# Transformer layer with differential and stick-breaking attention heads plus squared-ReLU MLP

A Trainium2 kernel in Tile, and a series of changes to it. Each change is traced through the code, then its result is given.

The kernel streams the weights in chunks of four 128-row blocks through `wpool`, and later also `mlp_w`. Each half chunk becomes one job: ScalarE and VectorE split it into a high part `wh` and a low part `wl`, and TensorE adds three products per block into `ps_acc` banks, and later also `mlp_ps` banks. `run_jobs` lists conversions a few jobs ahead of the matmuls, runs hooks at the start of a job and `after` at its end, and steps generators that carry attention beside the projections. The residual lives in `xt`; the second norm's scale is applied after the squared ReLU, and `finish_tokens` applies the last norm and stores the rows. Dependencies between listed reads and writes, together with the slots of each tag, order the engines.

## The inputs

The reference program's inputs, by name, type and shape:

~~~text
x: float32 [1, 256, 2048]
ln1: float32 [1, 2048]
w_in: float32 [1, 2048, 6144]
lambda_q1: float32 [1, 64]
lambda_k1: float32 [1, 64]
lambda_q2: float32 [1, 64]
lambda_k2: float32 [1, 64]
diff_head_norm: float32 [1, 128]
sb_head_norm: float32 [1, 128]
w_out: float32 [1, 2048, 2048]
ln2: float32 [1, 2048]
w_mlp_in: float32 [1, 2048, 8192]
w_mlp_out: float32 [1, 8192, 2048]
ln_f: float32 [2048]
~~~

## The kernel

This version passes the check below.

~~~python
import math
from collections import deque
from contextlib import ExitStack
import concourse.bass as bass
import concourse.tile as tile
from concourse import mybir
from concourse.masks import make_identity
from concourse._compat import with_exitstack
F32 = mybir.dt.float32
F32R = mybir.dt.float32r
BF16 = mybir.dt.bfloat16
AF = mybir.ActivationFunctionType
ALU = mybir.AluOpType
AX = mybir.AxisListType
PSUM = bass.MemoryType.PSUM
P = 128
S = 256
D = 2048
DFF = 4 * D
NT = S // P
KT = D // P
NB = 512
CK = 4
HK = 2
HG = 4
EPS = 1e-6
TINY = 1e-36
NEG = -1e30
BIG = 2.0 ** 95
FMAX = 3.4028235e38
LN_IN = 2.0 ** -32
LN_OUT = -16.0 * math.log(2.0)
LAM_INIT = 0.8 - 0.6 * math.exp(-0.3 * 0)
W_BUFS = 3
S_BUFS = 4
AHEAD = 3
@with_exitstack
def tile_hybrid_layer(
    ctx: ExitStack,
    tc: tile.TileContext,
    x: bass.AP,
    ln1: bass.AP,
    w_in: bass.AP,
    lambda_q1: bass.AP,
    lambda_k1: bass.AP,
    lambda_q2: bass.AP,
    lambda_k2: bass.AP,
    diff_head_norm: bass.AP,
    sb_head_norm: bass.AP,
    w_out: bass.AP,
    ln2: bass.AP,
    w_mlp_in: bass.AP,
    w_mlp_out: bass.AP,
    ln_f: bass.AP,
    rope: bass.AP,
    out: bass.AP,
):
    nc = tc.nc
    nc.scalar.preload_act_table_set("natural_log_exp_and_others")
    cpool = ctx.enter_context(tc.tile_pool(name="cpool", bufs=1))
    wpool = ctx.enter_context(tc.tile_pool(name="wpool", bufs=W_BUFS))
    spool = ctx.enter_context(tc.tile_pool(name="spool", bufs=S_BUFS))
    apool = ctx.enter_context(tc.tile_pool(name="apool", bufs=16))
    tiny = ctx.enter_context(tc.tile_pool(name="tiny", bufs=4))
    x_v = x[0].rearrange("(t p) c -> p t c", p=P)
    xt = [cpool.tile([P, NT, NB], F32, tag=f"x{nb}", name=f"x{nb}") for nb in range(4)]
    rows1 = cpool.tile([KT, P], F32, name="rows1")
    rows2 = cpool.tile([KT + 2, P], F32, name="rows2")
    lamv = cpool.tile([P, 4, 64], F32, name="lamv")
    rope_t = cpool.tile([P, NT, 2, 16], F32, name="rope_t")
    def small_loads():
        nc.sync.dma_start(rows2[0:KT, :], ln2[0].rearrange("(k p) -> k p", p=P))
        nc.sync.dma_start(rows2[KT:KT + 1, :], diff_head_norm)
        nc.sync.dma_start(rows2[KT + 1:KT + 2, :], sb_head_norm)
        nc.sync.dma_start(rope_t, rope)
        for i, l in enumerate((lambda_q1, lambda_k1, lambda_q2, lambda_k2)):
            nc.sync.dma_start(lamv[:, i, :], l[0].partition_broadcast(P))
    ident = cpool.tile([P, P], F32, name="ident")
    make_identity(nc, ident)
    one_c = cpool.tile([P, 1], F32, name="one_c")
    nc.vector.memset(one_c, 1.0)
    eps_c = cpool.tile([P, 1], F32, name="eps_c")
    nc.vector.memset(eps_c, EPS * LN_IN)
    lnout_c = cpool.tile([P, 1], F32, name="lnout_c")
    nc.vector.memset(lnout_c, LN_OUT)
    three_c = cpool.tile([P, 1], F32, name="three_c")
    nc.vector.memset(three_c, 3.0)
    identb = cpool.tile([P, P], BF16, name="identb")
    nc.gpsimd.tensor_copy(identb, ident)
    negtri = cpool.tile([P, P], F32, name="negtri")
    nc.gpsimd.memset(negtri, -1.0)
    nc.gpsimd.affine_select(out=negtri, in_=negtri, compare_op=ALU.is_ge, fill=0.0,
                            base=0, pattern=[[-1, P]], channel_multiplier=1)
    negone = cpool.tile([P, P], F32, name="negone")
    nc.gpsimd.memset(negone, -1.0)
    dmask = cpool.tile([P, 2 * P], BF16, name="dmask")
    smask = cpool.tile([P, 2 * P], BF16, name="smask")
    nc.gpsimd.memset(dmask, 0.0)
    nc.gpsimd.memset(smask, 0.0)
    for seg in (0, 1):
        sl = dmask[:, seg * P:(seg + 1) * P]
        nc.gpsimd.affine_select(out=sl, in_=sl, compare_op=ALU.is_ge, fill=NEG,
                                base=0, pattern=[[-1, P]], channel_multiplier=1)
        sl = smask[:, seg * P:(seg + 1) * P]
        nc.gpsimd.affine_select(out=sl, in_=sl, compare_op=ALU.is_ge, fill=NEG,
                                base=-1, pattern=[[1, P]], channel_multiplier=-1)
    negtri_r = cpool.tile([P, P], F32R, name="negtri_r")
    nc.vector.tensor_copy(negtri_r, negtri)
    def rsqrt_mean(ss, n, width, name, r, eps=EPS, most=FMAX):
        v = tiny.tile([P, n], F32, tag=f"v{n}", name=f"v_{name}")
        nc.vector.tensor_scalar(v, ss, 1.0 / width, eps, op0=ALU.mult, op1=ALU.add)
        nc.vector.tensor_scalar(v, v, TINY, BIG, op0=ALU.max, op1=ALU.min)
        lv = tiny.tile([P, n], F32, tag=f"lv{n}", name=f"lv_{name}")
        nc.scalar.activation(lv, v, AF.Ln, scale=LN_IN)
        r0 = tiny.tile([P, n], F32, tag=f"r0{n}", name=f"r0_{name}")
        nc.scalar.activation(r0, lv, AF.Exp, scale=-0.5, bias=lnout_c)
        a = tiny.tile([P, n], F32, tag=f"a{n}", name=f"a_{name}")
        nc.vector.scalar_tensor_tensor(a, v, -0.5, r0, op0=ALU.mult, op1=ALU.mult)
        nc.vector.tensor_tensor(a, a, r0, op=ALU.mult)
        nc.vector.scalar_tensor_tensor(a, a, 1.5, r0, op0=ALU.add, op1=ALU.mult)
        nc.vector.scalar_tensor_tensor(r, ss, most, a, op0=ALU.is_le, op1=ALU.mult)
    def split_pair(dst, ps, g, per_kt):
        if per_kt:
            for j in range(HK):
                pj = ps[:, j * S:(j + 1) * S]
                nc.scalar.activation(dst[:, j, 0, :], pj, AF.Copy, scale=g[:, j:j + 1])
                nc.vector.scalar_tensor_tensor(dst[:, j, 1, :], pj, g[:, j:j + 1],
                                               dst[:, j, 0, :].bitcast(F32),
                                               op0=ALU.mult, op1=ALU.subtract)
        else:
            pv = ps.rearrange("p (k s) -> p k s", k=HK)
            nc.scalar.activation(dst[:, :, 0, :], pv, AF.Copy, scale=g)
            nc.vector.scalar_tensor_tensor(dst[:, :, 1, :], pv, g,
                                           dst[:, :, 0, :].bitcast(F32),
                                           op0=ALU.mult, op1=ALU.subtract)
    jobs = []
    chunks = []
    def add_chunk(view, products, after=None, pools=None):
        c = len(chunks)
        chunks.append(view)
        nh = CK // HK
        for h in range(nh):
            jobs.append((c, h, products, after if h == nh - 1 else None, pools))
    wt = {}
    sp = {}
    mlp = {"n": 0}
    state = {"dma": 0, "conv": 0, "job": 0, "ahead": AHEAD}
    def issue_dma():
        c = state["dma"]
        if c < len(chunks):
            pool = mlp["w"] if "w" in mlp and c % 2 else wpool
            t = pool.tile([P, CK, NB], F32, tag="w", name=f"w{c}")
            if c == 0:
                for h in range(2):
                    cs = slice(h * S, (h + 1) * S)
                    nc.sync.dma_start(xt[0][:, :, cs], x_v[:, :, cs])
                    if h == 0:
                        nc.sync.dma_start(rows1, ln1[0].rearrange("(k p) -> k p", p=P))
                    nc.sync.dma_start(t[:, h * HK:(h + 1) * HK, :], chunks[0][:, h * HK:(h + 1) * HK, :])
            else:
                if c < len(xt):
                    nc.sync.dma_start(xt[c], x_v[:, :, c * NB:(c + 1) * NB])
                nc.sync.dma_start(t, chunks[c])
            if c == 1:
                small_loads()
            wt[c] = t
            state["dma"] += 1
    def issue_conv():
        i = state["conv"]
        if i >= len(jobs):
            return
        c, h, _, _, pools = jobs[i]
        state["conv"] += 1
        if c is None:
            return
        w = wt[c][:, h * HK:(h + 1) * HK, :]
        pool = mlp["split"] if "split" in mlp and i % 3 == 2 else spool
        ph, pl = pools or ((pool, "wh"), (pool, "wl"))
        wh = ph[0].tile([P, HK, NB], F32R, tag=ph[1], name=f"wh{i}")
        for j in (range(HK) if i == 0 else (slice(0, HK),)):
            state["wh"] = nc.scalar.copy(wh[:, j], w[:, j])
        wl = pl[0].tile([P, HK, NB], F32R, tag=pl[1], name=f"wl{i}")
        for j in (range(HK) if i == 0 else (slice(0, HK),)):
            state["wl"] = nc.vector.tensor_tensor(wl[:, j], w[:, j], wh[:, j].bitcast(F32), op=ALU.subtract)
        sp[i] = (wh, wl)
        if h == CK // HK - 1:
            del wt[c]
            issue_dma()
    side = deque()
    hooks = {}
    def tick(n=2):
        for task in list(side)[:n]:
            try:
                next(task)
            except StopIteration:
                side.remove(task)
    def run_jobs(upto, nside=2):
        while state["job"] < upto:
            i = state["job"]
            if i in hooks:
                hooks[i]()
            while state["conv"] < min(i + 1 + (state["ahead"] if i >= 6 else 1), len(jobs)):
                issue_conv()
            c, h, products, after, _ = jobs[i]
            products(h, *sp.pop(i, (None, None)))
            if after is not None:
                after()
            tick(nside)
            state["job"] += 1
    def products_acc(get_acc, act, k0, first, last):
        def f(h, wh, wl):
            acc = get_acc()
            for j in range(HK):
                kt = k0 + h * HK + j
                a = act(kt)
                for t in range(NT):
                    st = slice(t * P, (t + 1) * P)
                    s0 = first and h == 0 and j == 0
                    s1 = last and h == CK // HK - 1 and j == HK - 1
                    nc.tensor.matmul(acc[t], a[:, 0, st], wh[:, j, :], start=s0, stop=False)
                    nc.tensor.matmul(acc[t], a[:, 0, st], wl[:, j, :], start=False, stop=False)
                    state["mm"] = nc.tensor.matmul(acc[t], a[:, 1, st], wh[:, j, :], start=False, stop=s1)
        return f
    def products_T(get_acc, act, k0, done):
        def f(h, wh, wl):
            acc = get_acc()
            for i in range(NB // P):
                fs = slice(i * P, (i + 1) * P)
                for j in range(HK):
                    kt = k0 + h * HK + j
                    a = act(kt)
                    nc.tensor.matmul(acc[i], wh[:, j, fs], a.rearrange("p a s -> p (a s)"),
                                     start=kt == 0, stop=False, skip_group_check=True)
                    state["mm"] = nc.tensor.matmul(acc[i][:, S:2 * S], wl[:, j, fs], a[:, 0, :],
                                                   start=False, stop=kt == KT - 1, skip_group_check=True)
                if kt == KT - 1:
                    done(i)
        return f
    xs = [None] * (KT // HK)
    mixT = [None] * (KT // HK)
    def act_xs(kt):
        return xs[kt // HK][:, kt % HK]
    def act_mix(kt):
        return mixT[kt // HK][:, kt % HK]
    ps_acc = ctx.enter_context(tc.tile_pool(name="ps_acc", bufs=4, space=PSUM))
    ps_tp = ctx.enter_context(tc.tile_pool(name="ps_tp", bufs=1, space=PSUM))
    attn = ExitStack()
    ap_ = attn.enter_context(tc.tile_pool(name="attn", bufs=2))
    ps_sc = attn.enter_context(tc.tile_pool(name="ps_sc", bufs=1, space=PSUM))
    ps_o = attn.enter_context(tc.tile_pool(name="ps_o", bufs=1, space=PSUM))
    def norm_columns(rows, n, name):
        gps = ps_sc.tile([P, n], F32, tag="sc", name=f"ps_{name}")
        nc.tensor.transpose(gps, rows, ident[:n, :n])
        g = cpool.tile([P, n], F32, name=name)
        nc.vector.tensor_copy(g, gps)
        return g
    gT = {}
    ghd = cpool.tile([P, 1], F32, name="ghd")
    lamc = cpool.tile([P, 2], F32, name="lamc")
    epsc = cpool.tile([P, 1], F32, name="epsc")
    mostc = cpool.tile([P, 1], F32, name="mostc")
    ss1 = cpool.tile([P, NT, 4], F32, name="ss1")
    rstd1 = cpool.tile([P, NT], F32, name="rstd1")
    rstd_dq = cpool.tile([P, NT], F32, name="rstd_dq")
    rstd_row = {k: cpool.tile([P, S], F32, name=f"rstd_row_{k}") for k in ("sq", "sk")}
    def sumsq(dst, src, name):
        junk = cpool.tile([P, NB], F32, tag="junk", name=f"junk_{name}")
        nc.scalar.activation(junk, src, AF.Square, accum_out=dst)
    def x_columns(nb):
        def f():
            if nb == 0:
                gT[1] = norm_columns(rows1, KT, "g1T")
            for p2 in (2 * nb, 2 * nb + 1):
                pool, tag = ((ps_tp, "tp"), (ps_o, "o"))[p2 % 2]
                tp = pool.tile([P, HK * S], F32, tag=tag, name=f"xtp{p2}")
                for j in range(HK):
                    kt = p2 * HK + j
                    for t in range(NT):
                        nc.tensor.transpose(tp[:, j * S + t * P:j * S + (t + 1) * P],
                                            xt[nb][:, t, (kt % 4) * P:(kt % 4 + 1) * P], ident)
                xs[p2] = apool.tile([P, HK, 2, S], F32R, tag="act", name=f"xs{p2}")
                split_pair(xs[p2], tp, gT[1][:, p2 * HK:(p2 + 1) * HK], True)
        return f
    for nb in range(4):
        hooks[max(0, 2 * nb - 1)] = x_columns(nb)
    def x_norm():
        for nb in range(4):
            for t in range(NT):
                sumsq(ss1[:, t, nb:nb + 1], xt[nb][:, t, :], f"x{nb}{t}")
        ss1t = tiny.tile([P, NT], F32, tag="sst", name="ss1t")
        nc.vector.tensor_reduce(ss1t, ss1, axis=AX.X, op=ALU.add)
        rsqrt_mean(ss1t, NT, D, "rstd1", rstd1)
        nc.vector.tensor_scalar_mul(rstd_dq, rstd1, 64.0 ** -0.5)
        dg = ap_.tile([P, NT, P], F32, tag="on", name="rstd_diag", bufs=1)
        for t in range(NT):
            nc.vector.tensor_scalar_mul(dg[:, t, :], ident, rstd1[:, t:t + 1])
        rp = ps_sc.tile([P, S], F32, tag="sc", name="rstd_row_ps")
        nc.tensor.matmul(rp, negone, dg.rearrange("p t s -> p (t s)"), start=True, stop=True)
        nc.vector.tensor_scalar_mul(rstd_row["sk"], rp, -1.0)
        nc.vector.tensor_scalar_mul(rstd_row["sq"], rp, -(128.0 ** -0.5))
    def parameters():
        g = norm_columns(rows2, KT + 2, "g2T")
        gT[2] = g
        nc.vector.tensor_scalar_mul(ghd, g[:, KT:KT + 1], 1.0 - LAM_INIT)
        lamp = cpool.tile([P, 2, 64], F32, name="lamp")
        nc.vector.tensor_tensor(lamp, lamv[:, 0::2, :], lamv[:, 1::2, :], op=ALU.mult)
        lams = cpool.tile([P, 2], F32, name="lams")
        nc.vector.tensor_reduce(lams, lamp, axis=AX.X, op=ALU.add)
        lame = cpool.tile([P, 2], F32, name="lame")
        nc.scalar.activation(lame, lams, AF.Exp)
        neglam = cpool.tile([P, 1], F32, name="neglam")
        nc.vector.scalar_tensor_tensor(neglam, lame[:, 1:2], -LAM_INIT, lame[:, 0:1],
                                       op0=ALU.add, op1=ALU.subtract)
        size = cpool.tile([P, 1], F32, name="lamsize")
        nc.vector.scalar_tensor_tensor(size, neglam, -1.0, neglam, op0=ALU.mult, op1=ALU.max)
        nc.vector.tensor_scalar_max(size, size, 1.0)
        c = lamc[:, 0:1]
        nc.vector.reciprocal(c, size)
        nc.vector.tensor_tensor(lamc[:, 1:2], neglam, c, op=ALU.mult)
        nc.vector.scalar_tensor_tensor(epsc, c, EPS, c, op0=ALU.mult, op1=ALU.mult)
        nc.vector.scalar_tensor_tensor(mostc, c, FMAX, c, op0=ALU.mult, op1=ALU.mult)
    def x_norm_parameters():
        with ExitStack() as st:
            st.enter_context(tc.issue_after(state["wh"].ins))
            st.enter_context(tc.issue_after(state["wl"].ins))
            st.enter_context(tc.issue_after(state["mm"].ins))
            x_norm()
            parameters()
    hooks[6] = x_norm_parameters
    grp = {}
    def prep_task(kind):
        src = grp[kind, "src"]
        v = src.rearrange("p t (g c) -> p t g c", c=64)
        cs = rope_t[:, :, 0:1, :]
        sn = rope_t[:, :, 1:2, :]
        ro = ap_.tile([P, NT, 8, 16], F32, tag="ro", name=f"ro_{kind}", bufs=1)
        rs = ap_.tile([P, NT, 8, 16], F32, tag="rs", name=f"rs_{kind}", bufs=1)
        for t in range(NT):
            nc.vector.tensor_tensor(ro[:, t, :, 0:8], v[:, t, :, 8:16],
                                    sn[:, t, :, 0:8].broadcast_to([P, 8, 8]), op=ALU.mult)
            nc.vector.tensor_tensor(ro[:, t, :, 8:16], v[:, t, :, 0:8],
                                    sn[:, t, :, 8:16].broadcast_to([P, 8, 8]), op=ALU.mult)
            nc.vector.tensor_tensor(rs[:, t], v[:, t, :, 0:16],
                                    cs[:, t].broadcast_to([P, 8, 16]), op=ALU.mult)
            nc.vector.tensor_tensor(v[:, t, :, 0:16], ro[:, t], rs[:, t], op=ALU.add)
        yield
        dst = ap_.tile([P, HG, S], F32, tag="qkT", name=f"T_{kind}", bufs=4)
        for hp in range(HG // 2):
            tp = ps_tp.tile([P, 2 * S], F32, tag="tp", name=f"tp_{kind}_{hp}")
            for hh in range(2):
                h = hp * 2 + hh
                for t in range(NT):
                    nc.tensor.transpose(tp[:, hh * S + t * P:hh * S + (t + 1) * P],
                                        src[:, t, h * P:(h + 1) * P], ident)
            yield
            nc.vector.tensor_copy(dst[:, hp * 2:hp * 2 + 2, :],
                                  tp.rearrange("p (h s) -> p h s", h=2))
        grp[kind] = dst
    def finish_pair(o, g, kt2, name, **norm):
        ov = o.rearrange("p (g c) -> p g c", c=P)
        sq = ap_.tile([P, 4, P], F32, tag="sq", name=f"sq_{name}", bufs=1)
        nc.scalar.activation(sq, ov, AF.Square)
        ss = tiny.tile([P, 4], F32, tag="hss", name=f"hss_{name}")
        nc.vector.tensor_reduce(ss, sq, axis=AX.X, op=ALU.add)
        r = tiny.tile([P, 4], F32, tag="hr", name=f"hr_{name}")
        rsqrt_mean(ss, 4, P, name, r, **norm)
        on = ap_.tile([P, 4, P], F32, tag="on", name=f"on_{name}", bufs=1)
        nc.vector.tensor_tensor(on, ov, r.unsqueeze(2).broadcast_to([P, 4, P]), op=ALU.mult)
        yield
        tp = ps_tp.tile([P, 2 * S], F32, tag="tp", name=f"mtp_{name}")
        for i in range(4):
            nc.tensor.transpose(tp[:, i * P:(i + 1) * P], on[:, i, :], ident)
        yield
        mixT[kt2] = apool.tile([P, HK, 2, S], F32R, tag="act", name=f"mixT{kt2}")
        split_pair(mixT[kt2], tp, g, False)
    def diff_task(gi):
        while f"dk{gi}" not in grp:
            yield
        qT, kT, v = grp[f"dq{gi}"], grp[f"dk{gi}"], grp[f"dv{gi}", "src"]
        for h in range(HG):
            nm = f"d{gi}{h}"
            sc = ps_sc.tile([P, 2, 512], F32, tag="sc", name=f"sc_{nm}")
            for m in range(2):
                dm = slice(m * 64, (m + 1) * 64)
                nc.tensor.matmul(sc[:, m, P:3 * P], identb, dmask, start=True, stop=False,
                                 skip_group_check=True)
                nc.tensor.matmul(sc[:, m, 0:S], qT[dm, h, P:S], kT[dm, h, 0:S],
                                 start=False, stop=False, skip_group_check=True)
                nc.tensor.matmul(sc[:, m, S:S + P], qT[dm, h, 0:P], kT[dm, h, 0:P],
                                 start=False, stop=True, skip_group_check=True)
            yield
            nm4 = tiny.tile([P, 2, 2], F32, tag="nmax", name=f"nmax_{nm}")
            nc.vector.tensor_reduce(nm4[:, 1, :], sc[:, :, 0:S], axis=AX.X, op=ALU.max, negate=True)
            nc.vector.tensor_reduce(nm4[:, 0, :], sc[:, :, S:S + P], axis=AX.X, op=ALU.max, negate=True)
            e = ap_.tile([P, 2, 3 * P], F32, tag="e", name=f"e_{nm}", bufs=3)
            es = tiny.tile([P, 2, 2], F32, tag="es", name=f"es_{nm}")
            segs = {1: slice(0, S), 0: slice(S, S + P)}
            for qt in (1, 0):
                for m in range(2):
                    nc.scalar.activation(e[:, m, segs[qt]], sc[:, m, segs[qt]], AF.Exp,
                                         bias=nm4[:, qt, m:m + 1],
                                         accum_out=es[:, qt, m:m + 1])
            er = tiny.tile([P, 2, 2], F32, tag="er", name=f"er_{nm}")
            nc.vector.reciprocal(er, es)
            nc.vector.tensor_tensor(er, er, lamc.unsqueeze(1).broadcast_to([P, 2, 2]), op=ALU.mult)
            w = e[:, 0, :]
            for qt in (1, 0):
                s = segs[qt]
                nc.vector.tensor_scalar_mul(e[:, 1, s], e[:, 1, s], er[:, qt, 1:2])
                nc.vector.scalar_tensor_tensor(w[:, s], w[:, s], er[:, qt, 0:1], e[:, 1, s],
                                               op0=ALU.mult, op1=ALU.add)
            yield
            tp = ps_tp.tile([P, 2 * S], F32, tag="tp", name=f"wtp_{nm}")
            for i in range(3):
                nc.tensor.transpose(tp[:, i * P:(i + 1) * P], w[:, i * P:(i + 1) * P], ident)
            wT = ap_.tile([P, 3 * P], F32, tag="wT", name=f"wT_{nm}")
            nc.scalar.copy(wT, tp[:, :3 * P])
            yield
            if h % 2 == 0:
                o = ps_o.tile([P, 512], F32, tag="o", name=f"o_{nm}")
            pv_products(o, h, [wT[:, S:S + P]], [wT[:, 0:P], wT[:, P:S]], v)
            if h % 2 == 1:
                yield
                yield from finish_pair(o, ghd, (gi * HG + h) // 2, nm, eps=epsc, most=mostc)
    def pv_products(o, h, lhs0, lhs1, v):
        for qt, lhs in ((0, lhs0), (1, lhs1)):
            c0 = ((h % 2) * 2 + qt) * P
            for kb, l in enumerate(lhs):
                nc.tensor.matmul(o[:, c0:c0 + P], l, v[:, kb, h * P:(h + 1) * P],
                                 start=kb == 0, stop=kb == len(lhs) - 1)
    def sb_task(gi):
        while f"sk{gi}" not in grp:
            yield
        qT, kT = grp[f"sq{gi}"], grp[f"sk{gi}"]
        for hp in range(HG // 2):
            nm = f"s{gi}{hp}"
            sc = ps_sc.tile([P, 2, 512], F32, tag="sc", name=f"sc_{nm}")
            for hh in range(2):
                h = hp * 2 + hh
                nc.tensor.matmul(sc[:, hh, P:3 * P], identb, smask, start=True, stop=False,
                                 skip_group_check=True)
                for i, (kb, qt) in enumerate(((0, 1), (0, 0), (1, 1))):
                    nc.tensor.matmul(sc[:, hh, i * P:(i + 1) * P], kT[:, h, kb * P:(kb + 1) * P],
                                     qT[:, h, qt * P:(qt + 1) * P],
                                     start=False, stop=False, skip_group_check=True)
            yield
            z = sc[:, :, :3 * P]
            t = ap_.tile([P, 2, 3 * P], F32, tag="e", name=f"t_{nm}", bufs=3)
            nc.scalar.activation(t, z, AF.Abs)
            nc.scalar.activation(t, t, AF.Exp, scale=-1.0)
            nc.scalar.activation(t, t, AF.Ln, bias=one_c)
            nc.vector.scalar_tensor_tensor(t, z, 0.0, t, op0=ALU.max, op1=ALU.add)
            th = ap_.tile([P, 2, 3 * P], F32R, tag="th", name=f"th_{nm}", bufs=1)
            tl = ap_.tile([P, 2, 3 * P], F32R, tag="tl", name=f"tl_{nm}", bufs=1)
            nc.scalar.copy(th, t)
            nc.vector.tensor_tensor(tl, t, th.bitcast(F32), op=ALU.subtract)
            yield
            yield
            for hh in range(2):
                nc.tensor.matmul(sc[:, hh, 0:P], negone, t[:, hh, 2 * P:3 * P],
                                 start=False, stop=False, skip_group_check=True)
                nc.tensor.matmul(sc[:, hh, 0:3 * P], negtri_r, th[:, hh, :],
                                 start=False, stop=False, skip_group_check=True)
                nc.tensor.matmul(sc[:, hh, 0:3 * P], negtri_r, tl[:, hh, :],
                                 start=False, stop=True, skip_group_check=True)
            yield
            a = ap_.tile([P, 2, 3 * P], F32, tag="e", name=f"a_{nm}", bufs=3)
            nc.scalar.activation(a, z, AF.Exp)
            while (f"sv{gi}", "src") not in grp:
                yield
            yield
            v = grp[f"sv{gi}", "src"]
            o = ps_o.tile([P, 512], F32, tag="o", name=f"o_{nm}")
            for hh in range(2):
                pv_products(o, hp * 2 + hh, [a[:, hh, P:2 * P]], [a[:, hh, 0:P], a[:, hh, 2 * P:3 * P]], v)
            yield
            yield from finish_pair(o, gT[2][:, KT + 1:KT + 2], KT // HK // 2 + (gi * HG + hp * 2) // 2, nm)
    cols = {"dq": 0, "dk": 1024, "dv": 2048, "sq": 3072, "sk": 4096, "sv": 5120}
    order = [f"{k}{g}" for g2 in ("d", "s") for g in range(2) for k in (g2 + "q", g2 + "k", g2 + "v")]
    def proj_T_block(kind):
        c0 = cols[kind[:2]] + int(kind[2]) * NB
        acc = {}
        dst = {}
        def get_acc():
            if not acc:
                for i in range(HG):
                    acc[i] = ps_acc.tile([P, NB], F32, tag="acc", name=f"acc_{kind}{i}")
                dst[0] = ap_.tile([P, HG, S], F32, tag="qkT", name=f"T_{kind}", bufs=4)
            return acc
        def done(i):
            t1 = ap_.tile([P, S], F32, tag="t1", name=f"t1_{kind}{i}", bufs=1)
            nc.scalar.copy(t1, acc[i][:, S:2 * S])
            nc.vector.tensor_tensor(t1, acc[i][:, 0:S], t1, op=ALU.add)
            nc.vector.tensor_tensor(dst[0][:, i, :], t1, rstd_row[kind[:2]], op=ALU.mult)
        def after():
            grp[kind] = dst[0]
            if kind[1] == "k":
                side.append(sb_task(int(kind[2])))
        for c in range(KT // CK):
            view = w_in[0, c * CK * P:(c + 1) * CK * P, c0:c0 + NB].rearrange("(k p) n -> p k n", p=P)
            add_chunk(view, products_T(get_acc, act_xs, c * CK, done), after if c == KT // CK - 1 else None)
    def proj_block(kind):
        c0 = cols[kind[:2]] + int(kind[2]) * NB
        acc = {}
        def get_acc():
            if not acc:
                for t in range(NT):
                    acc[t] = ps_acc.tile([P, NB], F32, tag="acc", name=f"acc_{kind}{t}")
            return acc
        def after():
            isv = kind[1] == "v"
            dst = ap_.tile([P, NT, NB], F32, tag="v" if isv else "qk", name=f"src_{kind}",
                           bufs=2)
            sc_ = rstd_dq if kind[1] == "q" else rstd1
            for t in range(NT):
                nc.scalar.activation(dst[:, t, :], acc[t], AF.Copy, scale=sc_[:, t:t + 1])
            grp[kind, "src"] = dst
            if not isv:
                side.append(prep_task(kind))
            if kind[:2] == "dv":
                side.append(diff_task(int(kind[2])))
        for c in range(KT // CK):
            view = w_in[0, c * CK * P:(c + 1) * CK * P, c0:c0 + NB].rearrange("(k p) n -> p k n", p=P)
            add_chunk(view, products_acc(get_acc, act_xs, c * CK, c == 0, c == KT // CK - 1),
                      after if c == KT // CK - 1 else None)
    for kind in order:
        (proj_T_block if kind[:2] in ("sq", "sk") else proj_block)(kind)
    n_proj = len(jobs)
    oacc = {}
    def get_oacc(nb):
        def f():
            if nb not in oacc:
                oacc[nb] = [ps_acc.tile([P, NB], F32, tag="acc", name=f"oacc{nb}{t}") for t in range(NT)]
            return oacc[nb]
        return f
    ss2 = cpool.tile([P, NT, 4], F32, name="ss2")
    xs2 = [None] * (KT // HK)
    def x2_task(nb):
        for p2 in range(nb * 2, nb * 2 + 2):
            tp = ps_tp.tile([P, HK * S], F32, tag="tp", name=f"x2tp{p2}")
            for j in range(HK):
                kt = p2 * HK + j
                for t in range(NT):
                    nc.tensor.transpose(tp[:, j * S + t * P:j * S + (t + 1) * P],
                                        xt[nb][:, t, (kt % 4) * P:(kt % 4 + 1) * P], ident)
            yield
            xs2[p2] = apool.tile([P, HK, 2, S], F32R, tag="act", name=f"xs2_{p2}")
            split_pair(xs2[p2], tp, gT[2][:, p2 * HK:(p2 + 1) * HK], True)
    def oafter(nb):
        def f():
            for t in range(NT):
                nc.vector.tensor_tensor(xt[nb][:, t, :], xt[nb][:, t, :], oacc[nb][t], op=ALU.add)
            side.append(x2_task(nb))
            for t in range(NT):
                sumsq(ss2[:, t, nb:nb + 1], xt[nb][:, t, :], f"x2{nb}{t}")
        return f
    def out_chunk(nb, c):
        view = w_out[0, c * CK * P:(c + 1) * CK * P, nb * NB:(nb + 1) * NB].rearrange("(k p) n -> p k n", p=P)
        last = c == KT // CK - 1
        add_chunk(view, products_acc(get_oacc(nb), act_mix, c * CK, c == 0, last),
                  oafter(nb) if last else None)
    for nb in (0, 1):
        for c in range(KT // CK - 1):
            out_chunk(nb, c)
    n_out0 = len(jobs)
    for nb in (0, 1):
        out_chunk(nb, KT // CK - 1)
    for nb in (2, 3):
        for c in range(KT // CK):
            out_chunk(nb, c)
    n_out = len(jobs)
    def act_xs2(kt):
        while xs2[kt // HK] is None:
            tick()
        return xs2[kt // HK][:, kt % HK]
    def bank(name):
        i = mlp["n"] % 7
        mlp["n"] += 1
        pool = mlp["ps"] if i < 3 else ps_acc
        return pool.tile([P, NB], F32, tag="acc", name=name)
    FQ = 4
    FG = DFF // FQ // NB
    aT = {}
    ss3 = cpool.tile([P, NT, 5], F32, name="ss3")
    rs2 = {}
    def in_group(q, g):
        f0 = (q * FG + g) * NB
        acc = {}
        def get_acc():
            if not acc:
                for i in range(NB // P):
                    acc[i] = bank(f"ia{q}{g}{i}")
            return acc
        def evacuate(i):
            nm = f"{q}{g}{i}"
            kt = g * 4 + i
            if i % 2 == 0:
                pair = apool.tile([P, HK, 2, S], F32R, tag="act", name=f"aT{nm}")
                aT[q, kt // 2] = pair
            pair = aT[q, kt // 2]
            t1 = mlp["sb"].tile([P, S], F32, tag="t1", name=f"t1_{nm}")
            nc.scalar.copy(t1, acc[i][:, S:2 * S])
            s = mlp["sb"].tile([P, S], F32, tag="s", name=f"s_{nm}")
            nc.vector.tensor_tensor(s, acc[i][:, 0:S], t1, op=ALU.add)
            nc.vector.scalar_tensor_tensor(s, s, 0.0, s, op0=ALU.max, op1=ALU.mult)
            nc.scalar.copy(pair[:, i % 2, 0, :], s)
            nc.vector.tensor_tensor(pair[:, i % 2, 1, :], s, pair[:, i % 2, 0, :].bitcast(F32),
                                    op=ALU.subtract)
        for c in range(KT // CK):
            view = w_mlp_in[0, c * CK * P:(c + 1) * CK * P, f0:f0 + NB].rearrange("(k p) n -> p k n", p=P)
            add_chunk(view, products_T(get_acc, act_xs2, c * CK, evacuate))
    def out_group(q, nb):
        acc = {}
        def get_acc():
            if not acc:
                for t in range(NT):
                    acc[t] = bank(f"ma{q}{nb}{t}")
            return acc
        def act(kt):
            return aT[q, kt // 2][:, kt % 2]
        def after():
            for t in range(NT):
                residual(nb, t, acc[t], slice(0, NB))
                if q == FQ - 1:
                    square_sum(nb, t, slice(0, NB), nb)
                    nc.vector.tensor_tensor(xt[nb][:, t, :], xt[nb][:, t, :],
                                            lnf_t[:, nb * NB:(nb + 1) * NB], op=ALU.mult)
        r0 = q * (DFF // FQ)
        views = [w_mlp_out[0, r0 + c * CK * P:r0 + (c + 1) * CK * P,
                           nb * NB:(nb + 1) * NB].rearrange("(k p) n -> p k n", p=P)
                 for c in range(KT // CK)]
        if (q, nb) != (FQ - 1, 3):
            for c in range(KT // CK):
                add_chunk(views[c], products_acc(get_acc, act, c * CK, c == 0, c == KT // CK - 1),
                          after if c == KT // CK - 1 else None)
            return
        kept = {}
        half = NB // 2
        def passes(o, t, cs, kt, w):
            a = act(kt)
            wh, wl = w
            st = slice(t * P, (t + 1) * P)
            j = kt % HK
            nc.tensor.matmul(o, a[:, 0, st], wh[:, j, cs], start=kt == 0, stop=False)
            nc.tensor.matmul(o, a[:, 0, st], wl[:, j, cs], start=False, stop=False)
            nc.tensor.matmul(o, a[:, 1, st], wh[:, j, cs], start=False, stop=kt == KT - 1)
        def first_token_tile(c):
            def f(h, wh, wl):
                kept[c * (CK // HK) + h] = (wh, wl)
                for j in range(HK):
                    passes(get_acc()[0], 0, slice(0, NB), c * CK + h * HK + j, (wh, wl))
            return f
        def first_done():
            residual(nb, 0, acc[0], slice(0, NB))
            base = square_base(0, nb)
            square_sum(nb, 0, slice(0, NB), nb)
            finish_tokens(0, base)
        def second_token_tile(hc):
            def f(h, wh, wl):
                o = acc[1] if hc == 0 else bank("ma_last")
                cs = slice(hc * half, (hc + 1) * half)
                for kt in range(KT):
                    passes(o[:, :half], 1, cs, kt, kept[kt // HK])
                residual(nb, 1, o[:, :half], cs)
                if hc == 1:
                    base = square_base(1, nb + 1)
                square_sum(nb, 1, cs, nb + hc)
                if hc == 1:
                    finish_tokens(1, base)
            return f
        act_tag = (apool, "act")
        for c in range(KT // CK):
            add_chunk(views[c], first_token_tile(c), first_done if c == KT // CK - 1 else None,
                      (act_tag, act_tag) if c < 2 else None)
        for hc in range(2):
            jobs.append((None, 0, second_token_tile(hc), None, None))
    def residual(nb, t, acc, cs):
        y = xt[nb][:, t, cs]
        nc.vector.scalar_tensor_tensor(y, acc, rs2["r"][:, t:t + 1], y, op0=ALU.mult, op1=ALU.add)
    def square_sum(nb, t, cs, i):
        y = xt[nb][:, t, cs]
        junk = cpool.tile([P, NB], F32, tag="junk", name=f"junk3{nb}{t}{i}")
        nc.scalar.activation(junk[:, cs], y, AF.Square, accum_out=ss3[:, t, i:i + 1])
    def square_base(t, n):
        b = tiny.tile([P, 1], F32, tag="sqb", name=f"sqb{t}")
        nc.vector.tensor_reduce(b, ss3[:, t, 0:n], axis=AX.X, op=ALU.add)
        return b
    def finish_tokens(t, base):
        last = ss3[:, t, 3 + t:4 + t]
        vm = tiny.tile([P, 1], F32, tag="fvm", name=f"fvm{t}")
        nc.vector.tensor_scalar(vm, last, base, BIG, op0=ALU.add, op1=ALU.min)
        lv = tiny.tile([P, 1], F32, tag="flv", name=f"flv{t}")
        nc.scalar.activation(lv, vm, AF.Ln, bias=eps_c, scale=LN_IN / D)
        r0 = tiny.tile([P, 1], F32, tag="fr0", name=f"fr0{t}")
        nc.scalar.activation(r0, lv, AF.Exp, scale=-0.5, bias=lnout_c)
        v = tiny.tile([P, 1], F32, tag="fv", name=f"fv{t}")
        nc.vector.tensor_scalar(v, vm, 1.0 / D, EPS, op0=ALU.mult, op1=ALU.add)
        ok = tiny.tile([P, 1], F32, tag="fok", name=f"fok{t}")
        nc.vector.tensor_scalar(ok, last, base, FMAX, op0=ALU.add, op1=ALU.is_le)
        nc.vector.tensor_scalar_mul(ok, ok, -0.5)
        a = tiny.tile([P, 1], F32, tag="fa", name=f"fa{t}")
        nc.vector.tensor_tensor(a, v, r0, op=ALU.mult)
        nc.vector.scalar_tensor_tensor(a, a, r0, three_c, op0=ALU.mult, op1=ALU.subtract)
        rf = cpool.tile([P, 1], F32, tag=f"rf{t}", name=f"rf{t}")
        nc.vector.scalar_tensor_tensor(rf, a, r0, ok, op0=ALU.mult, op1=ALU.mult)
        o_v = out[0, t * P:(t + 1) * P, :]
        h = NB // 2
        pieces = [(nc.vector, 0, 0, h), (nc.scalar, 1, 0, NB), (nc.vector, 0, h, NB), (nc.vector, 2, 0, NB),
                  (nc.vector, 3, 0, NB)]
        for eng, nb, c0, c1 in pieces:
            y = xt[nb][:, t, c0:c1]
            cs = slice(nb * NB + c0, nb * NB + c1)
            if nb == 3:
                nc.vector.scalar_tensor_tensor(y, y, rf, lnf_t[:, cs], op0=ALU.mult, op1=ALU.mult)
            elif eng is nc.scalar:
                nc.scalar.activation(y, y, AF.Copy, scale=rf)
            else:
                nc.vector.tensor_scalar_mul(y, y, rf)
            (nc.scalar if eng is nc.scalar else nc.sync).dma_start(o_v[:, cs], y)
    for q in range(FQ):
        for g in range(FG):
            in_group(q, g)
        for nb in range(4):
            out_group(q, nb)
    for _ in range(W_BUFS):
        issue_dma()
    run_jobs(n_out0)
    while any(m is None for m in mixT):
        tick()
    attn.close()
    mlp["sb"] = ctx.enter_context(tc.tile_pool(name="mlp_sb", bufs=3))
    mlp["ps"] = ctx.enter_context(tc.tile_pool(name="mlp_ps", bufs=3, space=PSUM))
    lnf_t = mlp["sb"].tile([P, D], F32, tag="lnf", name="lnf_t", bufs=1)
    nc.sync.dma_start(lnf_t, ln_f.partition_broadcast(P))
    mlp["w"] = ctx.enter_context(tc.tile_pool(name="mlp_w", bufs=W_BUFS))
    mlp["split"] = ctx.enter_context(tc.tile_pool(name="mlp_split", bufs=2))
    for _ in range(W_BUFS):
        issue_dma()
    state["ahead"] = AHEAD + 2
    run_jobs(n_out)
    ss2t = cpool.tile([P, NT], F32, name="ss2t")
    nc.vector.tensor_reduce(ss2t, ss2, axis=AX.X, op=ALU.add)
    rr2 = cpool.tile([P, NT], F32, name="rr2")
    nc.vector.tensor_scalar(rr2, ss2t, 1.0 / D, EPS, op0=ALU.mult, op1=ALU.add)
    nc.vector.reciprocal(rr2, rr2)
    rs2["r"] = rr2
    run_jobs(len(jobs))
def _rope_table():
    import numpy as np
    inv = np.float32(500000.0) ** (-np.arange(0, 16, 2, dtype=np.float32) / np.float32(16))
    ang = np.arange(S, dtype=np.float32)[:, None] * inv.astype(np.float32)[None, :]
    c, s = np.cos(ang.astype(np.float64)), np.sin(ang.astype(np.float64))
    t = np.stack([np.concatenate([c, c], 1), np.concatenate([-s, s], 1)], 1).astype(np.float32)
    return np.ascontiguousarray(t.reshape(NT, P, 2, 16).transpose(1, 0, 2, 3))
_INS = ['x', 'ln1', 'w_in', 'lambda_q1', 'lambda_k1', 'lambda_q2', 'lambda_k2', 'diff_head_norm',
        'sb_head_norm', 'w_out', 'ln2', 'w_mlp_in', 'w_mlp_out', 'ln_f']
_OUTS = [((1, 256, 2048), 'float32')]
def kernel(**inputs):
    import numpy as _np
    import concourse.bacc as _bacc
    import concourse.tile as _tile
    from concourse import mybir as _mybir
    from concourse.bass_utils import run_bass_kernel_spmd as _run
    nc = _bacc.Bacc("TRN2", target_bir_lowering=False, num_devices=1)
    arrays, args = {}, []
    tensors = [(name, inputs[name]) for name in _INS] + [("rope", _rope_table())]
    for name, a in tensors:
        a = _np.ascontiguousarray(a)
        arrays[f"in_{name}_dram"] = a
        args.append(nc.dram_tensor(f"in_{name}_dram", a.shape, _mybir.dt.from_np(a.dtype), kind="ExternalInput").ap())
    for i, (shape, dtype) in enumerate(_OUTS):
        dt = _mybir.dt.from_np(_np.dtype(dtype))
        args.append(nc.dram_tensor(f"out_{i}_dram", shape, dt, kind="ExternalOutput").ap())
    with _tile.TileContext(nc, schedule_with_timeline_sim=True) as tc:
        tile_hybrid_layer(tc, *args)
    r = _run(nc, [arrays], core_ids=[0])
    got = tuple(r.results[0][f"out_{i}_dram"] for i in range(len(_OUTS)))
    return got[0]
~~~

## The check

Each version is built for the chip and then run in the instruction-level simulator with its race detector on. The run must end, and the outputs must be finite and agree with the reference within bounds. A version can fail by a data race (a PSUM bank conflict among them), a semaphore race, a deadlock, NaN or inf, wrong values, a read of memory that it has not written, or a refusal by the build. The simulator fills memory that was never written with NaN and refuses most reads of bytes that still belong to an earlier tile. Tile gives a tile its slot at its first write; tiles of one tag take their slots in the order in which the code first writes them, while other ready work may be reordered; a deadlock over slots is found when the kernel is built.

## Change 1, to the kernel above

~~~diff
--- before.py
+++ after.py
@@ -696,8 +696,7 @@
         v = tiny.tile([P, 1], F32, tag="fv", name=f"fv{t}")
         nc.vector.tensor_scalar(v, vm, 1.0 / D, EPS, op0=ALU.mult, op1=ALU.add)
         ok = tiny.tile([P, 1], F32, tag="fok", name=f"fok{t}")
-        nc.vector.tensor_scalar(ok, last, base, FMAX, op0=ALU.add, op1=ALU.is_le)
-        nc.vector.tensor_scalar_mul(ok, ok, -0.5)
+        nc.vector.tensor_scalar(ok, vm, BIG, -0.5, op0=ALU.is_lt, op1=ALU.mult)
         a = tiny.tile([P, 1], F32, tag="fa", name=f"fa{t}")
         nc.vector.tensor_tensor(a, v, r0, op=ALU.mult)
         nc.vector.scalar_tensor_tensor(a, a, r0, three_c, op0=ALU.mult, op1=ALU.subtract)
@@ -732,11 +731,6 @@
     mlp["ps"] = ctx.enter_context(tc.tile_pool(name="mlp_ps", bufs=3, space=PSUM))
     lnf_t = mlp["sb"].tile([P, D], F32, tag="lnf", name="lnf_t", bufs=1)
     nc.sync.dma_start(lnf_t, ln_f.partition_broadcast(P))
-    mlp["w"] = ctx.enter_context(tc.tile_pool(name="mlp_w", bufs=W_BUFS))
-    mlp["split"] = ctx.enter_context(tc.tile_pool(name="mlp_split", bufs=2))
-    for _ in range(W_BUFS):
-        issue_dma()
-    state["ahead"] = AHEAD + 2
     run_jobs(n_out)
     ss2t = cpool.tile([P, NT], F32, name="ss2t")
     nc.vector.tensor_reduce(ss2t, ss2, axis=AX.X, op=ALU.add)
~~~

The final norm's `ok` is computed from the clamped `vm` against `BIG`, and the extra `mlp_w` and `mlp_split` pools, their prefetch and the larger `ahead` are removed. Two things are to be checked: whether `ok` keeps and zeroes the rows that the reference requires, and whether the four-slot `wh` and `wl` tags of `spool` can hold every pair that `kept` retains from them until its last read.

`vm` is `last` plus `base`, cut at `BIG`, which is exactly 2^95 in fp32. The new line yields -0.5 for a sum below 2^95 and 0 otherwise. An infinite sum leaves `v` near 2^84 and `r0` near 2^-42, so `rf` is a finite number times 0. For finite sums above 2^95 the kernel above also worked from the cut `vm` and scaled every such row by 2^-42, whatever its size, so the zero replaces a scale that was already not the row's own. Rows below 2^95 keep their -0.5.

The last `out_group` queues eight split jobs. Chunks 0 and 1 put eight tiles in `apool`, beside eight of `aT`, in 16 slots; `xs2` had its last read before the 24 jobs of the other three `out_group` calls of this `q`. Chunks 2 and 3 make four `wh` and four `wl` in `spool`. The previous four holders belong to `out_group(3, 2)`, whose matmuls are listed before. The two `second_token_tile` jobs carry `None` and convert nothing, so no tile waits for a slot that `kept` holds.

Verdict: it passes the check.

Result: the version passed the check.

## Change 2, on top of change 1

~~~diff
--- before.py
+++ after.py
@@ -106,7 +106,7 @@
                                 base=-1, pattern=[[1, P]], channel_multiplier=-1)
     negtri_r = cpool.tile([P, P], F32R, name="negtri_r")
     nc.vector.tensor_copy(negtri_r, negtri)
-    def rsqrt_mean(ss, n, width, name, r, eps=EPS, most=FMAX):
+    def rsqrt_mean(ss, n, width, name, r, eps=EPS, most=BIG):
         v = tiny.tile([P, n], F32, tag=f"v{n}", name=f"v_{name}")
         nc.vector.tensor_scalar(v, ss, 1.0 / width, eps, op0=ALU.mult, op1=ALU.add)
         nc.vector.tensor_scalar(v, v, TINY, BIG, op0=ALU.max, op1=ALU.min)
@@ -143,13 +143,11 @@
             jobs.append((c, h, products, after if h == nh - 1 else None, pools))
     wt = {}
     sp = {}
-    mlp = {"n": 0}
-    state = {"dma": 0, "conv": 0, "job": 0, "ahead": AHEAD}
+    state = {"dma": 0, "conv": 0, "job": 0}
     def issue_dma():
         c = state["dma"]
         if c < len(chunks):
-            pool = mlp["w"] if "w" in mlp and c % 2 else wpool
-            t = pool.tile([P, CK, NB], F32, tag="w", name=f"w{c}")
+            t = wpool.tile([P, CK, NB], F32, tag="w", name=f"w{c}")
             if c == 0:
                 for h in range(2):
                     cs = slice(h * S, (h + 1) * S)
@@ -174,8 +172,7 @@
         if c is None:
             return
         w = wt[c][:, h * HK:(h + 1) * HK, :]
-        pool = mlp["split"] if "split" in mlp and i % 3 == 2 else spool
-        ph, pl = pools or ((pool, "wh"), (pool, "wl"))
+        ph, pl = pools or ((spool, "wh"), (spool, "wl"))
         wh = ph[0].tile([P, HK, NB], F32R, tag=ph[1], name=f"wh{i}")
         for j in (range(HK) if i == 0 else (slice(0, HK),)):
             state["wh"] = nc.scalar.copy(wh[:, j], w[:, j])
@@ -199,7 +196,7 @@
             i = state["job"]
             if i in hooks:
                 hooks[i]()
-            while state["conv"] < min(i + 1 + (state["ahead"] if i >= 6 else 1), len(jobs)):
+            while state["conv"] < min(i + 1 + (AHEAD if i >= 6 else 1), len(jobs)):
                 issue_conv()
             c, h, products, after, _ = jobs[i]
             products(h, *sp.pop(i, (None, None)))
@@ -569,6 +566,7 @@
         for c in range(KT // CK):
             out_chunk(nb, c)
     n_out = len(jobs)
+    mlp = {"n": 0}
     def act_xs2(kt):
         while xs2[kt // HK] is None:
             tick()
~~~

The default `most` of `rsqrt_mean` becomes `BIG`, the unused branches on `mlp` and `state["ahead"]` go, and `mlp` is created after the output-projection jobs are listed. Two things are to be checked: whether every sum `ss` that needs a nonzero `r` is at most the new default `most`, and whether `mlp` is bound before any function that reads it runs.

Only `x_norm` and the stick-breaking call of `finish_pair` use the default; the differential heads pass `most=mostc`. The sum of an `x` row exceeds 2^95 at a root mean square above 2^42. That row is also the start of the residual, and the version it starts from already returns zeros for a residual sum at or above `BIG` through `ALU.is_lt`. Later tokens now lose that row's key and value too, so the change is safe only while no `x` row is that large; the version it starts from, which passed, already wrote zeros for such a row. A stick-breaking `ss` adds 128 squares, so it needs a root mean square above 2^44. Its weights add up to at most 1, and its values come from rows scaled by `rstd1`, of norm at most about 45. Only a `w_in` column of norm above 2^38, with `ln1` applied, reaches the mask; every head short of that keeps its `r`.

`issue_dma` and `issue_conv` no longer read `mlp`. Its readers are `bank`, `evacuate` and the setup after `attn.close()`. `add_chunk` only appends views and closures, and `bank` is called inside jobs. `mlp = {"n": 0}` executes before the first `issue_dma()`, so each reader finds it bound. `AHEAD` is the 3 that `state["ahead"]` held.

Verdict: it passes the check.

Result: the version passed the check.

## Change 3, to the kernel above

~~~diff
--- before.py
+++ after.py
@@ -174,8 +174,7 @@
         if c is None:
             return
         w = wt[c][:, h * HK:(h + 1) * HK, :]
-        pool = mlp["split"] if "split" in mlp and i % 3 == 2 else spool
-        ph, pl = pools or ((pool, "wh"), (pool, "wl"))
+        ph, pl = pools or ((spool, "wh"), (spool, "wl"))
         wh = ph[0].tile([P, HK, NB], F32R, tag=ph[1], name=f"wh{i}")
         for j in (range(HK) if i == 0 else (slice(0, HK),)):
             state["wh"] = nc.scalar.copy(wh[:, j], w[:, j])
@@ -199,7 +198,7 @@
             i = state["job"]
             if i in hooks:
                 hooks[i]()
-            while state["conv"] < min(i + 1 + (state["ahead"] if i >= 6 else 1), len(jobs)):
+            while state["conv"] < min(i + 1 + (AHEAD if i >= 6 else 1), len(jobs)):
                 issue_conv()
             c, h, products, after, _ = jobs[i]
             products(h, *sp.pop(i, (None, None)))
~~~

Every split tile without its own `pools` now comes from `spool`, and the conversion lead stays at `AHEAD`, while `mlp_w` and the unused `mlp_split` pool remain. Two things are to be checked: whether `spool`'s four slots per tag cover the pairs in `kept` together with those converted ahead, and whether weight chunks alternating between `wpool` and `mlp["w"]` get their slots without a circular wait.

From job 6 on, the loop at job i lists conversions through i + 3, so pairs i to i + 3 hold four `wh` and four `wl`. Pair i + 3 takes the slot of pair i - 1, whose matmuls are already listed. In the last `out_group`, chunks 0 and 1 go to `apool`, and chunks 2 and 3 give `spool` exactly four pairs for `kept`. The jobs behind them carry `None` and convert nothing, so four slots cover the kept pairs and nothing is converted beyond them.

Job 108 starts with conversions 0 to 110 listed, so chunks 55, 56 and 57 occupy `wpool`. The three extra loads are 58 and 60 in `wpool` and 59 in `mlp["w"]`. Loads 58, 60 and then 62 wait for the conversions of 55, 56 and 57. Those conversions read loads issued earlier and need `spool` slots freed by earlier matmuls, so none waits for load 58 or a later one. Loads 59, 61 and 63 fill the three fresh slots of `mlp["w"]`. From chunk 58 on, converting chunk k lists load k + 6, which has the same parity and takes k's slot among three. Each load that waits for a slot does so for the conversion of an earlier chunk, so no circle closes over these slots.

Verdict: it passes the check.

Result: the version passed the check.

## Change 4, on top of change 2

~~~diff
--- before.py
+++ after.py
@@ -106,7 +106,7 @@
                                 base=-1, pattern=[[1, P]], channel_multiplier=-1)
     negtri_r = cpool.tile([P, P], F32R, name="negtri_r")
     nc.vector.tensor_copy(negtri_r, negtri)
-    def rsqrt_mean(ss, n, width, name, r, eps=EPS, most=BIG):
+    def rsqrt_mean(ss, n, width, name, r, eps=EPS, most=FMAX):
         v = tiny.tile([P, n], F32, tag=f"v{n}", name=f"v_{name}")
         nc.vector.tensor_scalar(v, ss, 1.0 / width, eps, op0=ALU.mult, op1=ALU.add)
         nc.vector.tensor_scalar(v, v, TINY, BIG, op0=ALU.max, op1=ALU.min)
~~~

The default `most` of `rsqrt_mean` goes from `BIG` to `FMAX`, so the final mask on `ss` admits larger finite sums. Two things are to be checked: whether `r` agrees with the reference for sums between `BIG` and `FMAX`, given the clamp of `v` to `BIG`, and whether a sum that overflows to infinity still gives a finite, zero `r`.

The mask is `nc.vector.scalar_tensor_tensor(r, ss, most, a, op0=ALU.is_le, op1=ALU.mult)`. For a sum up to 2^95 both limits give 1 times `a`, so `r` keeps its bits. Between `BIG` and `FMAX` the version it starts from gave 0. The clamp acts on `v`, which is `ss / width`: at width 2048 it bites above 2^106, at width 128 above 2^102. Below that `r` is now the corrected inverse root; above it `r` stays at 2^-47.5, finite but not the row's own. The only sums whose `r` changes are ones whose earlier `r`, 0, was not their inverse root either, and `FMAX` is the limit that the kernel above already has.

An infinite `ss` makes `v` infinite, and the `ALU.min` cuts it to 2^95. `AF.Ln` sees 2^63, `r0` is 2^-47.5 and `a` is finite. The Trainium skill's page "VectorE: DVE Perf Modes" states that a constant operand is an fp32 immediate; 3.4028235e38 rounds there to the largest finite value. Infinity is not at most that value, so `r` is 0 times a finite `a`.

Verdict: it passes the check.

Result: the version passed the check.

## Change 5, to the kernel above

~~~diff
--- before.py
+++ after.py
@@ -33,6 +33,7 @@
 LAM_INIT = 0.8 - 0.6 * math.exp(-0.3 * 0)
 W_BUFS = 3
 S_BUFS = 4
+WARM0, WARM1 = 5, 3
 AHEAD = 3
 @with_exitstack
 def tile_hybrid_layer(
@@ -75,6 +76,8 @@
         nc.sync.dma_start(rope_t, rope)
         for i, l in enumerate((lambda_q1, lambda_k1, lambda_q2, lambda_k2)):
             nc.sync.dma_start(lamv[:, i, :], l[0].partition_broadcast(P))
+    idle = cpool.tile([P, NB], BF16, name="idle")
+    nc.vector.memset(idle, 0.0)
     ident = cpool.tile([P, P], F32, name="ident")
     make_identity(nc, ident)
     one_c = cpool.tile([P, 1], F32, name="one_c")
@@ -161,7 +164,7 @@
                 if c < len(xt):
                     nc.sync.dma_start(xt[c], x_v[:, :, c * NB:(c + 1) * NB])
                 nc.sync.dma_start(t, chunks[c])
-            if c == 1:
+            if c == 3:
                 small_loads()
             wt[c] = t
             state["dma"] += 1
@@ -199,7 +202,7 @@
             i = state["job"]
             if i in hooks:
                 hooks[i]()
-            while state["conv"] < min(i + 1 + (state["ahead"] if i >= 6 else 1), len(jobs)):
+            while state["conv"] < min(i + 1 + state["ahead"], len(jobs)):
                 issue_conv()
             c, h, products, after, _ = jobs[i]
             products(h, *sp.pop(i, (None, None)))
@@ -255,6 +258,10 @@
         nc.vector.tensor_copy(g, gps)
         return g
     gT = {}
+    def keep_clock_up(n, name):
+        warm = ps_acc.tile([P, NB], F32, tag="acc", name=f"warm_{name}")
+        for _ in range(n):
+            nc.tensor.matmul(warm, idle[:, :P], idle, start=True, stop=True)
     ghd = cpool.tile([P, 1], F32, name="ghd")
     lamc = cpool.tile([P, 2], F32, name="lamc")
     epsc = cpool.tile([P, 1], F32, name="epsc")
@@ -266,23 +273,20 @@
     def sumsq(dst, src, name):
         junk = cpool.tile([P, NB], F32, tag="junk", name=f"junk_{name}")
         nc.scalar.activation(junk, src, AF.Square, accum_out=dst)
-    def x_columns(nb):
-        def f():
-            if nb == 0:
-                gT[1] = norm_columns(rows1, KT, "g1T")
-            for p2 in (2 * nb, 2 * nb + 1):
-                pool, tag = ((ps_tp, "tp"), (ps_o, "o"))[p2 % 2]
-                tp = pool.tile([P, HK * S], F32, tag=tag, name=f"xtp{p2}")
-                for j in range(HK):
-                    kt = p2 * HK + j
-                    for t in range(NT):
-                        nc.tensor.transpose(tp[:, j * S + t * P:j * S + (t + 1) * P],
-                                            xt[nb][:, t, (kt % 4) * P:(kt % 4 + 1) * P], ident)
-                xs[p2] = apool.tile([P, HK, 2, S], F32R, tag="act", name=f"xs{p2}")
-                split_pair(xs[p2], tp, gT[1][:, p2 * HK:(p2 + 1) * HK], True)
-        return f
-    for nb in range(4):
-        hooks[max(0, 2 * nb - 1)] = x_columns(nb)
+    def x_pair(p2):
+        if p2 == 0:
+            gT[1] = norm_columns(rows1, KT, "g1T")
+        pool, tag = ((ps_tp, "tp"), (ps_o, "o"))[p2 % 2]
+        tp = pool.tile([P, HK * S], F32, tag=tag, name=f"xtp{p2}")
+        for j in range(HK):
+            kt = p2 * HK + j
+            for t in range(NT):
+                nc.tensor.transpose(tp[:, j * S + t * P:j * S + (t + 1) * P],
+                                    xt[kt // 4][:, t, (kt % 4) * P:(kt % 4 + 1) * P], ident)
+        if p2 == 0:
+            keep_clock_up(WARM1, "b")
+        xs[p2] = apool.tile([P, HK, 2, S], F32R, tag="act", name=f"xs{p2}")
+        split_pair(xs[p2], tp, gT[1][:, p2 * HK:(p2 + 1) * HK], True)
     def x_norm():
         for nb in range(4):
             for t in range(NT):
@@ -326,7 +330,7 @@
             st.enter_context(tc.issue_after(state["mm"].ins))
             x_norm()
             parameters()
-    hooks[6] = x_norm_parameters
+    hooks[KT // HK] = x_norm_parameters
     grp = {}
     def prep_task(kind):
         src = grp[kind, "src"]
@@ -724,6 +728,16 @@
             out_group(q, nb)
     for _ in range(W_BUFS):
         issue_dma()
+    with tc.manual_schedule(engines={mybir.EngineType.PE, mybir.EngineType.Activation, mybir.EngineType.DVE}):
+        state["ahead"] = 0
+        keep_clock_up(WARM0, "a")
+        x_pair(0)
+        issue_conv()
+        for i in range(KT // HK - 1):
+            x_pair(i + 1)
+            issue_conv()
+            run_jobs(i + 1)
+    state["ahead"] = AHEAD
     run_jobs(n_out0)
     while any(m is None for m in mixT):
         tick()
~~~

The first jobs move into a `manual_schedule` block with `x_pair` and idle matmuls, `small_loads` is issued with a later chunk, and `x_norm_parameters` is hooked at job `KT // HK`. Two things are to be checked: whether `ps_acc` and `spool` slots free up in the fixed order, and whether `rstd_dq` is written before the first block's `after` reads it.

`ps_acc` has four slots. `keep_clock_up` takes two, for `warm_a` and `warm_b`, and the first block's `get_acc` takes two more, so none of them waits for another. `issue_conv` runs one job ahead: pair i + 1 takes the `spool` slot of pair i - 3, whose matmuls stand earlier in the fixed order. The slots close no circle.

`KT // HK` is 16 / 2 = 8. The block `dq0` has four chunks of two jobs, jobs 0 to 7, and its `after` belongs to job 7. The scheduled block runs jobs 0 to 6, and `run_jobs(n_out0)` begins at job 7. `if i in hooks` finds no entry for 7, so the products are listed and `after()` follows. For a `q` kind it takes `rstd_dq`, and ScalarE reads `scale=sc_[:, t:t + 1]` for both token tiles. The only writer is `nc.vector.tensor_scalar_mul(rstd_dq, rstd1, 64.0 ** -0.5)` in `x_norm`, listed when job 8 starts. Dependencies follow code order, so that write is placed behind the read, and ScalarE reads `rstd_dq` with nothing written in it.

Verdict: it reads memory that it has not written, or goes out of bounds.

Result: the version read memory that it had not written, or went out of bounds.

~~~text
RuntimeError: Attempt to read data for sbuf tensor rstd_dq_140 (id: 32) accessed memory that's uninitialized
~~~
